# A change to a kernel

A Trainium2 kernel in Tile. Each change is traced through the code before it is run; then its result is given, and at the end why.

## The inputs

From the reference program:

~~~python
D_MODEL = 1024
BATCH = 1
SEQ = 512
DEPTH = 2
HEAD_DIM = 128
N_MEM_TOK = 256
MEM_HEADS = 4
MEM_W = MEM_HEADS * HEAD_DIM
A_GROUPS = ((128, 1), (512, 4), (2048, 16))
N_A_GROUPS = len(A_GROUPS)
A_HEADS = 8
A_W = A_HEADS * HEAD_DIM
B_Q_HEADS = 8
B_KV_HEADS = 2
B_GROUP = B_Q_HEADS // B_KV_HEADS
B_W = B_Q_HEADS * HEAD_DIM
B_KV_W = B_KV_HEADS * HEAD_DIM
MIX_W = A_W
BRANCH_W = MIX_W + MEM_W
IN_A = 3 * N_A_GROUPS * A_W + MEM_W + BRANCH_W
IN_B = B_W + 2 * B_KV_W + MEM_W + BRANCH_W
ROPE_THETA = 500000.0
ROT_DIM_A = HEAD_DIM // 4
AXIAL_THETA = 10000.0
GRID_W = 64
Q_BLOCK = 128
EPS = 1e-6
N_A = (DEPTH + 1) // 2
N_B = DEPTH // 2
kernel_name = 'hybrid_dilated_axial_gqa_encoder'
_drawn_inputs = setup_inputs
def setup_inputs(seed: int = 0) -> dict:
    key = jax.random.key(seed)
    ks = jax.random.split(key, 16)
    nrm = jax.random.normal
    f32 = jnp.float32
    return {
        'x': nrm(ks[0], (BATCH, SEQ, D_MODEL), f32),
        'mem': nrm(ks[1], (BATCH, N_MEM_TOK, D_MODEL), f32),
        'norm_g': 1.0 + 0.01 * nrm(ks[2], (DEPTH, D_MODEL), f32),
        'mem_norm_g': 1.0 + 0.01 * nrm(ks[3], (DEPTH, D_MODEL), f32),
        'w_mem_kv': nrm(ks[4], (DEPTH, D_MODEL, 2 * MEM_W), f32) * D_MODEL ** -0.5,
        'mem_qn_g': 1.0 + 0.01 * nrm(ks[5], (DEPTH, HEAD_DIM), f32),
        'mem_kn_g': 1.0 + 0.01 * nrm(ks[6], (DEPTH, HEAD_DIM), f32),
        'w_out': nrm(ks[7], (DEPTH, BRANCH_W, D_MODEL), f32) * BRANCH_W ** -0.5,
        'w_in_a': nrm(ks[8], (N_A, D_MODEL, IN_A), f32) * D_MODEL ** -0.5,
        'qn_a': 1.0 + 0.01 * nrm(ks[9], (N_A, N_A_GROUPS, HEAD_DIM), f32),
        'kn_a': 1.0 + 0.01 * nrm(ks[10], (N_A, N_A_GROUPS, HEAD_DIM), f32),
        'w_in_b': nrm(ks[11], (N_B, D_MODEL, IN_B), f32) * D_MODEL ** -0.5,
        'qn_b': 1.0 + 0.01 * nrm(ks[12], (N_B, HEAD_DIM), f32),
        'kn_b': 1.0 + 0.01 * nrm(ks[13], (N_B, HEAD_DIM), f32),
    }
def setup_inputs(seed=0):
    import zlib
    import numpy as np
    out = dict(_drawn_inputs(seed))
    spreads = {}
    factors = {'norm_g': 8.0,
     'mem_norm_g': 8.0,
     'mem_qn_g': 8.0,
     'mem_kn_g': 8.0,
     'qn_a': 8.0,
     'kn_a': 8.0,
     'qn_b': 8.0,
     'kn_b': 8.0}
    for name, (base, spread) in spreads.items():
        noise = np.random.default_rng([zlib.crc32(name.encode()), seed]).standard_normal(out[name].shape)
        drawn = base * np.exp(spread * noise) if base else spread * noise
        out[name] = __import__('jax').numpy.asarray(drawn.astype(out[name].dtype))
    for name, factor in factors.items():
        out[name] = (out[name] * factor).astype(out[name].dtype)
    return out
~~~

## The kernel

This version passes the check below. Parts that the changes do not touch are left out, as marked.

~~~python
import math
from contextlib import ExitStack
import numpy as np
import concourse.bass as bass
import concourse.tile as tile
from concourse import mybir
from concourse._compat import with_exitstack
F32 = mybir.dt.float32
F32R = mybir.dt.float32r
AF = mybir.ActivationFunctionType
ALU = mybir.AluOpType
AX = mybir.AxisListType
PSUM = bass.MemoryType.PSUM
DRAM = bass.MemoryType.DRAM
D, S, NM = 1024, 512, 256
EPS = 1e-6
QS = 128 ** -0.5
TCKW = {}
Y_POOL, Y2 = ("S4", "S3", "22"), 0
NBIG, NM4, NS2, SCRATCH = 7, 23, 13, 2048
RING, LEAD = 4, 2
LO_POOL, XW, BOTH = {"W1b": ("22",)}, (1, 2, 0, 5), False
BULK, ACTIVE, MEM_AT, SET_AT, WARM, MEM_B, PREP_Y, ACC_AT, PREP_B, HALF, SC_POOL, SET_B = 2, 2, 3, 15, 1, 12, 1, 4, 1, {"a": 3, "b": 3, "o": 0}, False, 11
MEM_STEP = 1, 1
MEM_D = 4
PD, W_EARLY = (1, 2, 1, 1), True
EO = 1, 2, 1, 1, 1
YB = (1, 2, 1)
G_POOL = ((), (0, 1))
Y = [3, 2, 2, 2, 3, 2, 2, 1, 1, 1]
A_ORDER = "01234567mab"
PLAN = ["W2"] + ["T2"] * 2 + ["W1", "W2s"] + ["W2" if c.isdigit() else "W1" for c in A_ORDER[1:]] + ["W2"] + ["O1"] * 2 + ["T2b"] * 2 + ["W1b"] * 7 + ["W2b"] + ["O1"] * 2
KEEP = {"T2": 6, "T2b": 4, "O1": 4, "W1": 8, "W2": 9, "W2s": 8, "W1b": 5, "W2b": 8}
class Driver:
    def __init__(self):
        self.slot = 0
        self.urgent = []
        self.bulk = []
        self.after = []
        self.first = []
    def spawn(self, gen, delay=0):
        self.urgent.append([self.slot + delay, gen])
    def later(self, gen, delay=0):
        self.bulk.append([self.slot + delay, gen])
    def late(self, f):
        self.after.append(f)
    def soon(self, f):
        self.first.append(f)
    def _begin(self):
        first, self.first = self.first, []
        for f in first:
            f()
    def _step(self, q, t):
        try:
            t[0] = self.slot + max(1, next(t[1]))
        except StopIteration:
            q.remove(t)
    def tick(self, bulk=None):
        self.slot += 1
        self._begin()
        for t in list(self.urgent):
            if t[0] <= self.slot:
                self._step(self.urgent, t)
        n = bulk or BULK
        for t in self.bulk[:ACTIVE]:
            if n and t[0] <= self.slot:
                self._step(self.bulk, t)
                n -= 1
        for f in self.after:
            f()
        self.after = []
    def half(self):
        self._begin()
        for t in self.bulk[:1]:
            if t[0] <= self.slot + 1:
                self._step(self.bulk, t)
        for f in self.after:
            f()
        self.after = []
    def drain(self):
        while self.urgent or self.bulk or self.first:
            self.tick(ACTIVE)
@with_exitstack
def trunk_kernel(ctx: ExitStack, tc: tile.TileContext, x, mem, wall, norm_g, mem_norm_g, gcol,
                 qn_a, kn_a, qn_b, kn_b, ident_d, mask_d, tab_a, tab_b, out):
    nc = tc.nc
    V, A, G, T = nc.vector, nc.scalar, nc.gpsimd, nc.tensor
    pool = ctx.enter_context(tc.tile_pool(name="pool", bufs=1))
    small = ctx.enter_context(tc.tile_pool(name="small", bufs=6))
    psum = ctx.enter_context(tc.tile_pool(name="psum", bufs=4, space=PSUM))
    dram = ctx.enter_context(tc.tile_pool(name="dram", bufs=4, space=DRAM))
    ctx.enter_context(tc.manual_schedule())
    drv = Driver()
    def big(dt=F32, name="big"):
        return pool.tile([128, 2048], dt, tag="big", name=name, bufs=NBIG)
    def m4(dt=F32, name="m4"):
        return pool.tile([128, 1024], dt, tag="m4", name=name, bufs=NM4)
    def s2(dt=F32, name="s2"):
        return pool.tile([128, 512], dt, tag="s2", name=name, bufs=NS2)
    def pj(name="pj"):
        return psum.tile([128, 512], F32, tag="pj", name=name, bufs=4)
    def at(name="at"):
        return psum.tile([128, 512], F32, tag="at", name=name, bufs=4)
    def sm(n, name):
        return small.tile([128, n], F32, tag="sm%d" % n, name=name)
    def split(hi, lo, src, act=True):
        if act:
            A.copy(hi, src)
        else:
            V.tensor_copy(hi, src)
        V.tensor_tensor(lo, src, hi.bitcast(F32), ALU.subtract)
    def mm3(o, lh, ll, rh, rl, start, stop):
        T.matmul(o, lh, rh, start=start, stop=False, skip_group_check=True)
        T.matmul(o, lh, rl, start=False, stop=False, skip_group_check=True)
        T.matmul(o, ll, rh, start=False, stop=stop, skip_group_check=True)
    ORDER = ("21", "11", "T1", "T2", "22", "T3", "T4")
    SUMS = {"T1": ("12", "11", None), "T2": ("22", "T1", "T1"), "T3": ("22", "12", "12"), "T4": ("21", "T2", "21")}
    GROUPS = {"T2": (2, 2), "T2b": (2, 2), "O1": (1, 4)}
    class Weights:
        def __init__(self):
            self.items, self.last, self.need, self.allocs, self.sums = [], [], [], [], []
            d = g = 0
            for c, kind in enumerate(PLAN):
                base = len(self.items)
                if kind in GROUPS:
                    units, nb = GROUPS[kind]
                    for u in range(units):
                        for x in (2 * u, 2 * u + 1):
                            self.items.append((c, "P", x))
                            self.last.append(g + (u + 1) * nb - 1)
                            self.allocs.append(((c, "P", x), d, kind))
                            d += 1
                        self.need += [base + 2 * u + 2] * nb
                    g += units * nb
                else:
                    n = 1 if kind in ("W1", "W1b") else 2
                    for i, k in enumerate(ORDER):
                        for x in range(n):
                            self.items.append((c, k, x))
                            self.last.append(g)
                            self.need.append(len(self.items))
                            g += 1
                    a = []
                    for k in ("21", "11", "12", "22"):
                        for x in range(n):
                            a.append(((c, k, x), d, kind))
                            d += 1
                    if n == 2:
                        a.insert(6, ((c, "T1", 0), None, kind))
                        a.insert(8, ((c, "T1", 1), None, kind))
                    else:
                        a += [((c, k, 0), None, kind) for k in ("T1", "T2")]
                    self.allocs += a
                    for k in ("T1", "T2", "T3", "T4"):
                        for x in range(n):
                            s, t, o = SUMS[k]
# ... lines 157 to 177 left out
        def use(self, key):
            r = self.root.get(key, key)
            self.users[r] -= 1
            if not self.users[r]:
                self.live -= 1
        def alloc(self):
            key, d, kind = self.allocs.pop(0)
            self.live += 1
            self.tile[key] = m4(name="wl")
            self.at[key] = self.g
            return key, d
        def dma(self, most=9):
            while self.allocs and self.allocs[0][1] is not None and self.live < KEEP[self.allocs[0][2]] and most:
                most -= 1
                key, d = self.alloc()
                nc.sync.dma_start(self.tile[key], wall[d])
        def ripe(self, key, force):
            return key in self.tile and (force or self.g - self.at[key] >= (LEAD if key[1][0] != "T" else 1))
        def sum(self, force=False, want=None):
            for n, (key, s, t, o) in enumerate(self.sums[:12]):
                if want and key != want:
                    continue
                if not (self.ripe(s, force) and self.ripe(t, force)):
                    continue
                if o is None and (self.allocs[0][0] != key or self.live >= KEEP[self.allocs[0][2]]):
                    continue
                if o in self.is_item and o not in self.lo_done:
                    continue
                if key[1] == "T3" and (key[0], "T1", key[2]) not in self.at:
                    continue
                if o is None:
# ... lines 209 to 215 left out
                self.sums.pop(n)
                return True
            return False
        def hi(self, force=False):
            i = self.n_hi
            if i >= len(self.items) or not self.ripe(self.items[i], force):
                return False
            if i >= RING and self.last[i - RING] > self.g:
                return False
            self.n_hi += 1
            wh = pool.tile([128, 1024], F32R, tag="wh", name="wh", bufs=RING)
            wo = pool.tile([128, 1024], F32R, tag="wo", name="wo", bufs=RING)
            A.copy(wh, self.tile[self.items[i]])
            self.hi_at.append(self.g)
            self.op.append((wh, wo))
            return True
        def lo(self):
            i = self.n_lo
            self.n_lo += 1
            wh, wo = self.op[i]
            (G if self.items[i][1] in LO_POOL.get(PLAN[self.items[i][0]], "") else V).tensor_tensor(wo, self.tile[self.items[i]], wh.bitcast(F32), ALU.subtract)
            self.lo_done.add(self.items[i])
            self.use(self.items[i])
        def ready(self, n):
            while self.n_lo < n:
                if self.n_hi == self.n_lo:
                    key = self.items[self.n_hi]
                    if key not in self.tile:
                        self.dma()
                    if key not in self.tile:
                        assert self.sum(True, key), (self.g, key)
                    assert self.hi(True), (self.g, key)
                self.lo()
        def advance(self):
            self.g += 1
            if self.n_lo < self.n_hi and self.hi_at[self.n_lo] < self.g:
                self.lo()
            self.sum()
            self.hi()
            self.dma()
            if self.g + 1 < len(self.need):
                self.ready(self.need[self.g + 1])
        def take(self):
            assert self.n_lo > self.taken, (self.g, self.taken)
            self.taken += 1
            return self.op[self.taken - 1]
    W = Weights()
    def chunk(units, nb, group, evac):
        ps = [None] * nb
        for u in range(units):
            w = []
            for h, l in (W.take(), W.take()):
                w += [(h[:, k * 512:(k + 1) * 512], l[:, k * 512:(k + 1) * 512]) for k in range(2)]
            for b in range(nb):
                if u == 0:
                    ps[b] = pj()
                group(w, u, b, ps[b])
                W.advance()
                if u == units - 1:
                    drv.spawn(evac(b, ps[b]), 2)
                drv.tick()
    n_half = [0]
    PRODUCTS = (("12", 0, True), ("11", 1, True), ("S1", 0, True), ("S2", 1, False), ("S4", 0, False), ("S3", 1, False), ("22", 0, True))
    def s_chunk(n, act, ev, tokens=True, pre=None, half=False):
        units, per = n // 256, 1024 // n
        bank, snap = [None, None], {}
        def keep(name, u, b):
            t = snap[name, u] = s2(name="sn")
            A.copy(t, b)
            yield 1
            if name == "s3":
                c = snap["s5", u]
                G.tensor_tensor(c, t, c, ALU.add)
                yield 2
                yield from ev("22", u, c)
        def add(q, name, u, b):
            t = snap[name, u]
            V.tensor_tensor(t, b, t, ALU.add)
            yield 1
            yield from ev(q, u, t)
        after = ((keep, "z"), (add, "11", "z"), (keep, "s5"), (keep, "s2"), (add, "12", "s2"), (keep, "s3"), (add, "21", "s3"))
        for i, (a, s, fresh) in enumerate(PRODUCTS):
            while a not in act:
                drv.tick()
            if fresh:
                bank[s] = [pj() for _ in range(units)]
            for x in range(units):
                wh, wo = [t.rearrange("p (k c) -> p k c", c=n) for t in W.take()]
                ah, al = act[a][:, 0], act[a][:, 1]
                for b in range(2):
                    if pre and i == x == 0 and b:
                        pre()
                    if half and b:
                        n_half[0] += 1
                        if n_half[0] % half == 0:
                            drv.half()
                    o = bank[s][b] if units == 2 else bank[s][0][:, b * 256:(b + 1) * 256]
                    bs = slice(b * 128, (b + 1) * 128)
                    for k in range(per):
                        kk = x * per + k
                        st, sp = fresh and kk == 0 and (units == 2 or b == 0), kk == 3
                        if tokens:
                            mm3(o, ah[:, kk, bs], al[:, kk, bs], wh[:, k], wo[:, k], st, sp)
                        else:
                            mm3(o, wh[:, k, bs], wo[:, k, bs], ah[:, kk], al[:, kk], st, sp)
                W.advance()
                if x == units - 1:
                    f, *arg = after[i]
                    for u in range(units):
                        d = 2 if f is keep else 2 + u + (units == 1 and i == 6)
                        drv.spawn(f(*arg, u, bank[s][u]), d)
                drv.tick()
    def rstd_of(ss, n):
        r = sm(n, "rstd")
        e = sm(n, "mse")
        G.tensor_scalar(e, ss, EPS, None, ALU.add)
        G.tensor_tensor(r, e, half[:, 0:n], ALU.pow)
        return r
    ident = pool.tile([128, 128], F32, name="ident")
    gc = pool.tile([128, 10], F32, name="gc")
    gk = pool.tile([128, 3], F32, name="gk")
    tabs = pool.tile([128, 2048], F32, tag="tabs", name="tabs", bufs=1)
    mask = tabs[:, 0:512]
    ropeA = tabs[:, 512:2048].rearrange("p (c b s e) -> p c b s e", c=2, b=4, s=6)
    half = pool.tile([128, 8], F32, name="half")
    ones = pool.tile([1, 128], F32, name="ones")
    V.memset(half, -0.5)
    V.memset(ones, 1.0)
    A.activation(small.tile([128, 1], F32, tag="sm1", name="warm"), half[:, 0:1], AF.Exp)
    class Act:
        def __init__(self, n):
            per = 1024 // n
            self.tiles = [[m4(F32R, "act").rearrange("p (k t) -> p k t", k=per) for _ in range(8 // per)] for _ in range(2)]
            self.part = [[t[:, k] for t in ts for k in range(per)] for ts in self.tiles]
            self.per = per
        def block(self, part, j, cs):
            return self.tiles[part][4 * j // self.per][:, 4 * j % self.per:4 * j % self.per + 4, cs]
    def norm_1(xb, both=False):
        ss = sm(2, "ss")
        for j in range(2):
            jk = s2(name="sq")
            if both and j:
                V.tensor_tensor_reduce(jk, xb[j], xb[j], 1.0 / 1024.0, 0.0, ALU.mult, ALU.add, ss[:, j:j + 1])
            else:
                A.activation(jk, xb[j], AF.Square, scale=1.0 / 32.0, accum_out=ss[:, j:j + 1])
        r, e = sm(1, "rstd"), sm(1, "mse")
        G.tensor_tensor(e, ss[:, 0:1], ss[:, 1:2], ALU.add)
        return rstd_of(e, 1)
    def norm_2(xb, r, row, js=(0, 1)):
        for j in js:
            V.scalar_tensor_tensor(xb[j], xb[j], r, row[j], ALU.mult, ALU.mult)
    def turn4(src, hi, lo, mid=None):
        p = at("xT")
        for k in range(4):
            T.transpose(p[:, k * 128:(k + 1) * 128], src[:, k * 128:(k + 1) * 128], ident)
        if mid:
            mid()
        split(hi, lo, p.rearrange("p (k t) -> p k t", k=4))
    def norm_3(xb, dst, c0, j):
        cs = slice(c0, c0 + 128)
        turn4(xb[j], dst.block(0, j, cs), dst.block(1, j, cs))
    def nat(b):
        return lambda act, p, k: act.part[p][k][:, b * 128:(b + 1) * 128]
    NAT = [nat(b) for b in range(4)]
    def proj_t(act, sels, evac):
        def group(w, u, b, p):
            for k in range(4):
                kk = 4 * u + k
                mm3(p, sels[b](act, 0, kk), sels[b](act, 1, kk), w[k][0], w[k][1], kk == 0, kk == 7)
        chunk(2, len(sels), group, evac)
    def put_h(H, k, c, src, *mid):
        if k not in H:
            H[k] = big(F32R, "h" + k).rearrange("p (a k t) -> p a k t", a=2, k=4)
        cs = slice(c * 128, (c + 1) * 128)
        turn4(src, H[k][:, 0, :, cs], H[k][:, 1, :, cs], *mid)
    def sum_h(low):
        s1 = s2(name="xs1")
        V.tensor_tensor(s1, low[0], low[1], ALU.add)
        return s1
    def sums_h(H, top, low, c, s1, sums):
        (a11, a12), a21 = top, low[0]
        s2_, s4 = s2(name="xs2"), s2(name="xs4")
        put_h(H, "S1", c, s1)
        V.tensor_tensor(s2_, s1, a11, ALU.subtract)
        G.tensor_tensor(a21, a11, a21, ALU.subtract)
        G.tensor_tensor(s4, a12, s2_, ALU.subtract)
        sums.append((s2_, s4, a21, low[1]))
    def rest_h(H, sums, d=1):
        for i, k in enumerate(("S2", "S4", "S3", "22")):
            for c in range(2):
                put_h(H, k, c, sums[c][i])
            yield d
    def head_sq(p, n=4):
        ss = sm(n, "hss")
        for j in range(n):
            jk = small.tile([128, 128], F32, tag="junk", name="junk", bufs=2)
            A.activation(jk, p[:, j * 128:(j + 1) * 128], AF.Square, scale=QS, accum_out=ss[:, j:j + 1])
        return rstd_of(ss, n)
    def head_mul(p, r, n=4, dst=None):
        xn = (s2(name="xn") if dst is None else dst).rearrange("p (a b) -> p a b", a=4)
        V.tensor_tensor(xn[:, 0:n], p.rearrange("p (a b) -> p a b", a=4)[:, 0:n],
                        r[:, 0:n, None].to_broadcast([128, n, 128]), ALU.mult)
        return xn
    def transpose4(xn, n=4):
        p = at("qT")
        for j in range(n):
            T.transpose(p[:, j * 128:(j + 1) * 128], xn[:, j, :], ident)
        return p.rearrange("p (a b) -> p a b", a=4)
    gq_m = [gc[:, 6 + i:7 + i] for i in range(2)]
    gk_m = [gc[:, 8 + i:9 + i] for i in range(2)]
    def halves(t):
        return [t[:, 0:512], t[:, 512:1024]]
    def row_load(name, src):
        t = m4(name="row")
        nc.sync.dma_start(t, src.to_broadcast([128, D]))
        rows[name] = halves(t)
    def row_bank(name, times=1):
        r = [at("row") for _ in range(2)]
        for j in (1, 0):
            for _ in range(times):
                T.matmul(r[j], ones, rows[name][j][0:1, :], start=True, stop=True)
        return r
    Ms = {}
    def mem_norm(layer):
        row_load("m", mem_norm_g[layer:layer + 1, :])
        t = [m4(name="m") for _ in range(2)]
        for b in range(2):
            nc.sync.dma_start(t[b], mem[b * 128:(b + 1) * 128])
        t = [halves(v) for v in t]
        yield MEM_D
        n = [norm_1(t[0])]
        yield 1
        n.append(norm_1(t[1]))
        norm_2(t[0], n[0], rows["m"])
        yield 1
        norm_2(t[1], n[1], rows["m"])
        M = Act(NM)
        for b in range(2):
            for j in range(2):
                norm_3(t[b], M, b * 128, j)
            yield 1
        Ms[layer] = M
    def put_norm(q, gain, hi, lo):
        drv.late(lambda: A.activation(hi, q, AF.Copy, scale=gain))
        drv.soon(lambda: V.scalar_tensor_tensor(lo, q, gain, hi.bitcast(F32), ALU.mult, ALU.subtract))
        yield 1
    def mem_kv(layer, M):
        kt_ = [m4(F32R, "kmT").rearrange("p (h t) -> p h t", h=4) for _ in range(2)]
        vt_ = [m4(F32R, "vm").rearrange("p (b e) -> p b e", b=2) for _ in range(2)]
        def ev_k(b, p):
            r = head_sq(p)
            yield 1
            xn = head_mul(p, r)
            yield 1
            q = transpose4(xn)
            cs = slice(b * 128, (b + 1) * 128)
            yield from put_norm(q, gk_m[layer], kt_[0][:, :, cs], kt_[1][:, :, cs])
        def ev_v(b, p):
            A.copy(vt_[0][:, b], p)
            yield 1
            V.tensor_tensor(vt_[1][:, b], p, vt_[0][:, b].bitcast(F32), ALU.subtract)
        proj_t(M, NAT[:2], ev_k)
        proj_t(M, NAT[:2], ev_v)
        return kt_, vt_
    def pipeline(n, *stages, ready=None, step=1):
        last = max(k for k, _, _ in stages)
        for t in range(n + last):
            while ready and t < n and not ready(t):
                yield 1
            for k, f, late in stages:
                if 0 <= t - k < n:
                    if late:
                        drv.late(lambda f=f, i=t - k: f(i))
                    else:
                        f(t - k)
            yield step
    def mem_attn(qm, km, vm, put, step):
        sc, pr, pts, tp, oo = {}, {}, {}, {}, {}
        def score(i):
            h, b2 = divmod(i, 2)
            sp = sc[i] = at("sm").rearrange("p (b k) -> p b k", b=2)
            for j in range(2):
                cs = slice((2 * b2 + j) * 128, (2 * b2 + j + 1) * 128)
                mm3(sp[:, j, :], qm[h // 2][0][:, h % 2, cs], qm[h // 2][1][:, h % 2, cs], km[0][:, h, :], km[1][:, h, :], True, True)
        def top(i):
            pr[i] = (sm(2, "nmm"), sm(2, "denm"), s2(name="pm").rearrange("p (b k) -> p b k", b=2))
            V.tensor_reduce(pr[i][0], sc[i], axis=AX.X, op=ALU.max, negate=True)
        def exps(i):
            nm, den, pp = pr[i]
            sp = sc.pop(i)
            for j in range(2):
                A.activation(pp[:, j], sp[:, j], AF.Exp, bias=nm[:, j:j + 1], accum_out=den[:, j:j + 1])
        def scale(i):
            _, den, pp = pr[i]
            rd = sm(2, "rdm")
            V.reciprocal(rd, den)
            for j in range(2):
                V.tensor_scalar(pp[:, j], pp[:, j], rd[:, j:j + 1], 0.5, ALU.mult, ALU.mult)
        def turn(i):
            pp = pr.pop(i)[2]
            pt2 = m4(F32R, "pmT").rearrange("p (a k q) -> p a k q", a=2, k=2)
            pts[i] = [pt2[:, 0], pt2[:, 1]]
            pt = tp[i] = at("pmt").rearrange("p (k q) -> p k q", k=2)
            for k in range(2):
                for j in range(2):
                    T.transpose(pt[:, k, j * 128:(j + 1) * 128], pp[:, j, k * 128:(k + 1) * 128], ident)
        def hi(i):
            A.copy(pts[i][0], tp[i])
        def lo(i):
            V.tensor_tensor(pts[i][1], tp.pop(i), pts[i][0].bitcast(F32), ALU.subtract)
        def pv(i):
            h, b2 = divmod(i, 2)
            p = pts.pop(i)
            if b2 == 0:
                oo[h] = at("om")
            for k in range(2):
                hs = slice(h * 128, (h + 1) * 128)
                mm3(oo[h][:, b2 * 256:b2 * 256 + 256], vm[0][:, k, hs], vm[1][:, k, hs], p[0][:, k], p[1][:, k],
                    k == 0, k == 1)
        def out_(i):
            h, b2 = divmod(i, 2)
            if b2:
                os = put(h)
                A.copy(os, oo.pop(h))
                put(h, os)
        yield from pipeline(8, (0, score, 0), (4, pv, 0), (3, turn, 0), (2, scale, 0), (1, exps, 0),
                            (0, top, 1), (3, hi, 1), (3, lo, 1), (4, out_, 1), step=step)
    def out_rest(ys, acc, done, evac):
        for n in range(2):
            def group(w, u, b, p):
                cs = slice(b * 128, (b + 1) * 128)
                while any(y is None for y in ys):
                    drv.tick()
                for k in range(4):
                    mm3(p, ys[k][0][:, cs], ys[k][1][:, cs], w[k][0], w[k][1], k == 0, k == 3)
            def ev(b, p, n=n):
                V.tensor_tensor(acc[b][n], p, acc[b][n], ALU.add)
                yield 1
                while (n, b) not in done:
                    yield 1
                yield from evac(n, b, acc[b])
            chunk(1, 4, group, ev)
    def gates(od, o_done, on_pool):
        ys, yf, y_done, YW = [None] * 4, [None, None], set(), {}
        def gate(H, first, g, half=False):
# ... lines 561 to 563 left out
            def ev(q, u, t):
                i, j = int(q[0]) - 1, int(q[1]) - 1
                h0, ts = first + 2 * j, slice(i * 256, (i + 1) * 256)
                def load():
                    o = s2(name="og")
                    nc.sync.dma_start(o.rearrange("p (h t) -> p h t", h=2), od[h0:h0 + 2, :, ts].rearrange("h p t -> p h t"))
                    return o
# ... lines 571 to 573 left out
                yield 1
                V.scalar_tensor_tensor(t, th, 1.0, t, ALU.add, ALU.mult)
                yield 1
                if not o:
                    while not {h0, h0 + 1} <= o_done:
                        yield 1
                    o = load()
                    yield 1
                E = G if g in on_pool else V
                if g < 2:
                    E.tensor_tensor(yf[g][j][:, i * 512:(i + 1) * 512], t, o, ALU.mult)
                    y_done.add((g, i, j))
                    return
                E.tensor_tensor(t, t, o, ALU.mult)
                yield 1
                tv = t.rearrange("p (h t) -> p h t", h=2)
                A.copy(yt[j][0][:, :, ts], tv)
                yield 1
                V.tensor_tensor(yt[j][1][:, :, ts], tv, yt[j][0][:, :, ts].bitcast(F32), ALU.subtract)
                y_done.add((g, i, j))
                if {(2, 0, j), (2, 1, j)} <= y_done:
                    for k in range(2):
                        ys[2 * j + k] = (yt[j][0][:, k], yt[j][1][:, k])
            s_chunk(256, H, ev, tokens=False, half=half)
        def prep_y():
            def wait(*gi):
                while not {(g, i, j) for g, i in gi for j in range(2)} <= y_done:
                    yield 1
            def put(k, src):
                t = big(F32R, "y" + k)
                for j in range(2):
                    js = slice(j * 512, (j + 1) * 512)
                    lo = t[:, 1024 + j * 512:1024 + (j + 1) * 512]
                    A.copy(t[:, js], src[j])
                    (G if k in Y_POOL else V).tensor_tensor(lo, src[j], t[:, js].bitcast(F32), ALU.subtract)
                YW[k] = t.rearrange("p (a k t) -> p a k t", a=2, k=4)
            while None in yf:
                yield 1
            a11, a21, a12, a22 = [[yf[g][j][:, i * 512:(i + 1) * 512] for j in range(2)] for g in range(2) for i in range(2)]
            yield from wait((1, 0))
            put("12", a12)
            yield 1
            yield from wait((0, 0))
            put("11", a11)
            yield 1
            yield from wait((0, 1), (1, 1))
            s1 = [s2(name="ys") for _ in range(2)]
            s2_ = [s2(name="ys") for _ in range(2)]
            for j in range(2):
                V.tensor_tensor(s1[j], a21[j], a22[j], ALU.add)
            for j in range(2):
                (V if Y2 == 0 else G).tensor_tensor(s2_[j], s1[j], a11[j], ALU.subtract)
            yield 1
            put("S1", s1)
            yield 1
            put("S2", s2_)
            for j in range(2):
                G.tensor_tensor(a12[j], a12[j], s2_[j], ALU.subtract)
            for j in range(2):
                G.tensor_tensor(a21[j], a11[j], a21[j], ALU.subtract)
            yield 1
            for k, src in (("S4", a12), ("S3", a21), ("22", a22)):
                put(k, src)
                yield 1
        return gate, prep_y, YW, ys
    def out_proj(YW, ys, src, evac, tiles, half=False):
        acc, done = {}, set()
        def load():
            for i in range(2):
                for u, t in enumerate(tiles()):
                    nc.sync.dma_start(t, src[2 * i + u])
                    acc[2 * i + u] = halves(t)
                yield 2
        def ev(q, u, t):
            b, n = 2 * (int(q[0]) - 1) + u, int(q[1]) - 1
            while b not in acc:
                yield 1
            V.tensor_tensor(acc[b][n], t, acc[b][n], ALU.add)
            done.add((n, b))
        drv.spawn(load(), ACC_AT)
        s_chunk(512, YW, ev, half=half)
        out_rest(ys, acc, done, evac)
    xv = x.rearrange("(p c) d -> c p d", c=4)
    xt = [m4(name="x") for _ in range(4)]
    rows = {}
    nc.scalar.dma_start(ident, ident_d)
    row0 = m4(name="row0")[0:1, :]
    nc.sync.dma_start(row0, norm_g[0:1, :])
    rows["x0"] = halves(row0)
    for c, n in enumerate(XW):
        nc.sync.dma_start(xt[c], xv[c])
        W.dma(n)
    tabA = s2(name="tabA")[:, 0:256].rearrange("p (b c d) -> p b c d", b=2, c=4)
    grA = s2(name="grA")[:, 0:192].rearrange("p (s c) -> p s c", s=6)
    nc.sync.dma_start(gc, gcol)
    nc.sync.dma_start(mask, mask_d)
    nc.sync.dma_start(tabA, tab_a.rearrange("p (b c d) -> p b c d", b=2, c=4))
    nc.sync.dma_start(grA[:, 0:3], qn_a[0:1, :, 0:32].to_broadcast([128, 3, 32]))
    nc.sync.dma_start(grA[:, 3:6], kn_a[0:1, :, 0:32].to_broadcast([128, 3, 32]))
    H, H2 = {}, {}
    xb = [halves(t) for t in xt]
    nst = {}
    def prep():
        s1, sums = [], []
        for c in range(2):
            norm_2(xb[2 + c], nst[2 + c], first)
            s1.append(sum_h(xb[2 + c]))
        for c in range(2):
            yield PD[1 + c]
            sums_h(H, xb[c], xb[2 + c], c, s1[c], sums)
        yield PD[3]
        yield from rest_h(H, sums)
    def setup():
        V.tensor_tensor(gk, gc[:, 0:3], gc[:, 3:6], ALU.mult)
        V.tensor_scalar(gk, gk, QS, None, ALU.mult)
        V.tensor_scalar(gc[:, 6:8], gc[:, 6:8], QS, None, ALU.mult)
        V.memset(gk[0:32, :], 1.0)
        V.tensor_scalar(grA[:, 0:3], grA[:, 0:3], QS, None, ALU.mult)
        yield 1
        for cs_ in range(2):
            G.tensor_tensor(ropeA[:, cs_], tabA[:, cs_, :, None, :].to_broadcast([128, 4, 6, 32]),
                            grA[:, None].to_broadcast([128, 4, 6, 32]), ALU.mult)
            yield 1
    first = row_bank("x0", WARM)
    nst[0] = norm_1(xb[0], True)
    W.hi(True)
    norm_2(xb[0], nst[0], first, (1,))
    def mid():
        W.lo()
        nst[1] = norm_1(xb[1], BOTH)
    put_h(H, "12", 0, xb[0][1], mid)
    if W_EARLY:
        W.hi(True)
    norm_2(xb[1], nst[1], first, (1,))
    norm_2(xb[0], nst[0], first, (0,))
    norm_2(xb[1], nst[1], first, (0,))
    def second():
        put_h(H, "12", 1, xb[1][1])
        if not W_EARLY:
            W.hi(True)
        put_h(H, "11", 0, xb[0][0])
        nst[2] = norm_1(xb[2], BOTH)
        W.lo()
        put_h(H, "11", 1, xb[1][0])
        W.hi(True)
        nst[3] = norm_1(xb[3], BOTH)
    drv.spawn(prep(), PD[0])
    drv.spawn(setup(), SET_AT)
    v0d = dram.tile([S, D], F32, name="v0d", bufs=1)
    v0w = v0d.rearrange("(p c) d -> c p d", c=4)
    def ev_v0(q, u, t):
        i, j = int(q[0]) - 1, int(q[1]) - 1
        nc.sync.dma_start(v0w[2 * i + u][:, j * 512:(j + 1) * 512], t)
        yield 1
    drv.spawn(mem_norm(0), MEM_AT)
    s_chunk(512, H, ev_v0, pre=second)
    km, vm = mem_kv(0, Ms[0])
    od = dram.tile([12, 128, S], F32, name="od", bufs=1)
    o_done = set()
    def put_od(i, t=None):
        if t is None:
            return s2(name="o")
        nc.sync.dma_start(od[i], t)
        o_done.add(i)
    qm = [[m4(F32R, "qm").rearrange("p (h t) -> p h t", h=2) for _ in range(2)] for _ in range(2)]
    seen = [0]
    def ev_qm(q, u, t):
        i, j = int(q[0]) - 1, int(q[1]) - 1
        r = head_sq(t)
        yield 1
        head_mul(t, r, dst=t)
        yield 1
        p = at("qT")
        for n in range(4):
            T.transpose(p[:, n * 128:(n + 1) * 128], t[:, (n % 2 * 2 + n // 2) * 128:(n % 2 * 2 + n // 2 + 1) * 128], ident)
        p = p.rearrange("p (h t) -> p h t", h=2)
        hi, lo = [v[:, :, i * 256:(i + 1) * 256] for v in qm[j]]
        yield from put_norm(p, gq_m[0], hi, lo)
        seen[0] += 1
    s_chunk(256, H, ev_qm)
    def mem_a():
        while seen[0] < 4:
            yield 1
        yield from mem_attn(qm, km, vm, lambda h, t=None: put_od(8 + h, t), MEM_STEP[0])
    drv.later(mem_a())
    def head_chunk(h):
        qk0 = m4(name="qk0").rearrange("p (a t) -> p a t", a=2)
        qs = m4(name="qs").rearrange("p (a t) -> p a t", a=2)
        ks = m4(name="ks").rearrange("p (a t) -> p a t", a=2)
        v12 = m4(name="v12").rearrange("p (b a e) -> p b a e", b=4, a=2)
        n_done = [0]
        def ev(q, u, t):
            i, j = int(q[0]) - 1, int(q[1]) - 1
            b = 2 * i + u
            n, s0 = (2, 4) if j else (4, 0)
            r = head_sq(t, n)
            if j:
                A.copy(v12[:, b], t[:, 256:512].rearrange("p (a e) -> p a e", a=2))
            yield Y[0]
            xn = head_mul(t, r, n, dst=t)
            ta = small.tile([128, 4, 32], F32, tag="ta", name="ta", bufs=2)
            tb_ = small.tile([128, 4, 32], F32, tag="tb", name="tb", bufs=2)
            G.tensor_tensor(ta[:, 0:n], xn[:, 0:n, 0:32], ropeA[:, 0, b, s0:s0 + n], ALU.mult)
            G.tensor_tensor(tb_[:, 0:n], xn[:, 0:n, 0:32], ropeA[:, 1, b, s0:s0 + n], ALU.mult)
            yield Y[1]
            V.tensor_tensor(xn[:, 0:n, 0:16], ta[:, 0:n, 0:16], tb_[:, 0:n, 16:32], ALU.subtract)
            V.tensor_tensor(xn[:, 0:n, 16:32], ta[:, 0:n, 16:32], tb_[:, 0:n, 0:16], ALU.add)
            yield Y[2]
            p = transpose4(xn, n)
            cs = slice(b * 128, (b + 1) * 128)
            def put():
                if j:
                    A.activation(ks[:, 0, cs], p[:, 0], AF.Copy, scale=gk[:, 1:2])
                    V.tensor_scalar(ks[:, 1, cs], p[:, 1], gk[:, 2:3], None, ALU.mult)
                else:
                    A.copy(qs[:, :, cs], p[:, 1:3])
                    A.copy(qk0[:, 0].rearrange("p (a c) -> p c a", c=4)[:, b], p[:, 0])
                    V.tensor_scalar(qk0[:, 1].rearrange("p (a c) -> p c a", c=4)[:, b], p[:, 3], gk[:, 0:1], None, ALU.mult)
                n_done[0] += 1
            drv.late(put)
        s_chunk(512, H, ev)
        return qk0, qs, ks, v12, n_done
    MB = 3.0e38
    def attn_a(h, qk0, qs, ks, v12, n_done):
        while n_done[0] < 8:
            yield 1
        st = small.tile([128, 2, 2, 4], F32, tag="st", name="st", bufs=2)
        prob = [m4(name="p").rearrange("p (b k) -> p b k", b=4) for _ in range(2)]
        todo = []
        def exps():
            for o, b, c0, c1 in todo:
                A.activation(prob[o][:, b, c0:c1], prob[o][:, b, c0:c1], AF.Exp, bias=st[:, o, 0, b:b + 1],
                             scale=-1.0, accum_out=st[:, o, 1, b:b + 1])
            todo.clear()
        v0 = s2(name="v0").rearrange("p (b e) -> p b e", b=4)
        hs = slice(h * 128, (h + 1) * 128)
        nc.sync.dma_start(v0[:, 1:4], v0d[64:448, hs].rearrange("(b p) e -> p b e", p=128))
        nc.sync.dma_start(v0[0:64, 0], v0d[448:512, hs])
        nc.sync.dma_start(v0[64:128, 0], v0d[0:64, hs])
        G.memset(prob[0][:, 0, 0:64], 0.0)
        G.memset(prob[0][:, 3, 192:256], 0.0)
        for o in range(2):
            new = []
            for b2 in range(2):
                sp = at("sa").rearrange("p (b k) -> p b k", b=2)
                mine = []
                for i in range(2):
                    b = 2 * b2 + i
                    cs = slice(b * 128, (b + 1) * 128)
                    if o == 0:
                        lo, hi = max(0, 128 * b - 64), min(S, 128 * b + 192)
                        c0 = lo - (128 * b - 64)
                        c1 = c0 + hi - lo
                        T.matmul(sp[:, i, c0:c1], qk0[:, 0, cs], qk0[:, 1, lo:hi], start=True, stop=True, skip_group_check=True)
                    else:
                        c0, c1 = 0, 256
                        for gg in range(2):
                            T.matmul(sp[:, i, gg * 128:(gg + 1) * 128], qs[:, gg, cs], ks[:, gg, cs],
                                     start=True, stop=True, skip_group_check=True)
                    mine.append((o, b, c0, c1))
                def top(mine=mine, sp=sp):
                    for i, (o, b, c0, c1) in enumerate(mine):
                        V.tensor_tensor_reduce(prob[o][:, b, c0:c1], sp[:, i, c0:c1], mask[:, o * 256 + c0:o * 256 + c1],
                                               -1.0, MB, ALU.add, ALU.min, st[:, o, 0, b:b + 1])
# ... lines 838 to 845 left out
        ds = dram.tile([S, 2, 2], F32, name="ds")
        nat_v = ds.rearrange("(b p) o s -> p b o s", b=4)
        str_v = ds.rearrange("(p b) o s -> p b o s", b=4)
        stp = small.tile([128, 2, 4, 2], F32, tag="stp", name="stp", bufs=2)
        oth = small.tile([128, 2, 4, 2], F32, tag="oth", name="oth", bufs=2)
# ... lines 851 to 862 left out
        d = small.tile([128, 2, 8], F32, tag="d", name="d", bufs=2)
        V.tensor_tensor(d[:, 0], nm, own[:, :, 0], ALU.subtract)
        V.tensor_tensor(d[:, 1], nm, oth_[:, :, 0], ALU.subtract)
        e = small.tile([128, 2, 8], F32, tag="e", name="e", bufs=2)
        A.activation(e, d, AF.Exp)
        yield Y[5]
        w = small.tile([128, 2, 8], F32, tag="w", name="w", bufs=2)
# ... lines 870 to 875 left out
        c = small.tile([128, 2, 4], F32, tag="c", name="c", bufs=2)
# ... lines 877 to 880 left out
        def scale(o):
            for b in range(4):
                c0, c1 = (64 if o == 0 and b == 0 else 0), (192 if o == 0 and b == 3 else 256)
                V.tensor_scalar(prob[o][:, b, c0:c1], prob[o][:, b, c0:c1], c[:, o, b:b + 1], 0.5, ALU.mult, ALU.mult)
        def turn(o):
            pts[o] = m4(name="pT").rearrange("p (k t) -> p k t", k=2)
            for k in range(2):
                pt = at("pt")
                for b in range(4):
                    T.transpose(pt[:, b * 128:(b + 1) * 128], prob[o][:, b, k * 128:(k + 1) * 128], ident)
                drv.late(lambda pt=pt, k=k: A.copy(pts[o][:, k], pt) if k == 0 else V.tensor_copy(pts[o][:, k], pt))
        def pv(o):
            oo = at("oo")
            for b in range(4):
                cs = slice(b * 128, (b + 1) * 128)
                for k in range(2):
                    lhs = v0[:, (b + k) % 4] if o == 0 else v12[:, b, k]
                    T.matmul(oo[:, cs], lhs, pts[o][:, k, cs], start=(k == 0), stop=(k == 1), skip_group_check=True)
            def comb():
                if o:
                    A.copy(rs, oo)
                else:
                    V.tensor_tensor(rs.rearrange("p (b a) -> p b a", b=4), oo.rearrange("p (a b) -> p b a", b=4),
                                    rs.rearrange("p (b a) -> p b a", b=4), ALU.add)
# ... lines 905 to 925 left out
    x1d = dram.tile([4, 128, D], F32, name="x1d", bufs=1)
    row_load("x1", norm_g[1:2, :])
    x1b, sums_b = {}, []
    def ev_o(n, b, x1):
        if n:
# ... lines 931 to 937 left out
            if b < 2:
                put_h(H2, "12", b, x1[1])
                put_h(H2, "11", b, x1[0])
            else:
                s1 = sum_h(x1)
# ... lines 943 to 949 left out
    ropeB = pool.tile([128, 2048], F32, tag="tabs", name="tabs", bufs=1).rearrange("p (a c b e) -> p a c b e", a=2, c=2, b=4)
# ... lines 951 to 955 left out
    def setup_b():
        V.tensor_scalar(grB[:, 0], grB[:, 0], QS, None, ALU.mult)
        for qk in range(2):
            for cs_ in range(2):
                G.tensor_tensor(ropeB[:, qk, cs_].rearrange("p b (h e) -> p b h e", h=2),
                                tb_raw[:, cs_, :, None, :].to_broadcast([128, 4, 2, 64]),
                                grB[:, qk].rearrange("p (h e) -> p h e", h=2)[:, None].to_broadcast([128, 4, 2, 64]), ALU.mult)
        yield 1
    drv.spawn(setup_b(), SET_B)
    od_b = dram.tile([12, 128, S], F32, name="odb", bufs=1)
    o_done_b = set()
    def put_ob(i, t=None):
        if t is None:
            return s2(name="o")
        nc.sync.dma_start(od_b[i], t)
        o_done_b.add(i)
    def turn_h(t):
        p = at("qT")
        for n in range(4):
            m = n % 2 * 2 + n // 2
            T.transpose(p[:, n * 128:(n + 1) * 128], t[:, m * 128:(m + 1) * 128], ident)
        return p.rearrange("p (h t) -> p h t", h=2)
# ... lines 978 to 980 left out
    def ev_qmb(q, u, t):
        i, j = int(q[0]) - 1, int(q[1]) - 1
        r = head_sq(t)
        yield 1
        head_mul(t, r, dst=t)
        yield 1
        p = turn_h(t)
        hi, lo = [v[:, :, i * 256:(i + 1) * 256] for v in qm_b[j]]
        yield from put_norm(p, gq_m[1], hi, lo)
        seen_b[0] += 1
    s_chunk(256, H2, ev_qmb)
    def mem_b():
        while seen_b[0] < 4:
            yield 1
        yield from mem_attn(qm_b, km, vm, lambda h, t=None: put_ob(8 + h, t), MEM_STEP[1])
    drv.later(mem_b())
    def rope_b(t, qk, i):
        def v(x):
            return x.rearrange("p (b h e) -> p b h e", b=2, h=2)
        ta, sb = s2(name="ta"), s2(name="sb")
        V.tensor_tensor(v(ta), v(t), ropeB[:, qk, 0, 2 * i:2 * i + 2, None, :].to_broadcast([128, 2, 2, 128]), ALU.mult)
        G.tensor_tensor(v(sb), v(t), ropeB[:, qk, 1, 2 * i:2 * i + 2, None, :].to_broadcast([128, 2, 2, 128]), ALU.mult)
        yield YB[1]
        x, ta, sb = [y.rearrange("p (a e) -> p a e", a=4) for y in (t, ta, sb)]
        V.tensor_tensor(x[:, :, 0:64], ta[:, :, 0:64], sb[:, :, 64:128], ALU.subtract)
        V.tensor_tensor(x[:, :, 64:128], ta[:, :, 64:128], sb[:, :, 0:64], ALU.add)
        yield YB[2]
    def ev_rot(t, qk, i, hi, lo):
        r = head_sq(t)
        yield YB[0]
        head_mul(t, r, dst=t)
        yield from rope_b(t, qk, i)
        p = turn_h(t)
        drv.late(lambda: A.copy(hi, p))
        drv.soon(lambda: V.tensor_tensor(lo, p, hi.bitcast(F32), ALU.subtract))
        yield 1
# ... lines 1017 to 1019 left out
    def ev_kv(q, u, t):
        i, j = int(q[0]) - 1, int(q[1]) - 1
        if j:
            hi, lo = [v[:, 2 * i:2 * i + 2] for v in vb]
            tv = t.rearrange("p (b e) -> p b e", b=2)
            A.copy(hi, tv)
            yield 1
            V.tensor_tensor(lo, tv, hi.bitcast(F32), ALU.subtract)
        else:
            yield from ev_rot(t, 1, i, *[v[:, :, i * 256:(i + 1) * 256] for v in kbT])
        n_rot[0] += 1
    s_chunk(256, H2, ev_kv, half=HALF.get("kv"))
    qs_b = []
    def attn_b():
        sc, pr, pts, tp, rs, oo = {}, {}, {}, {}, {}, {}
        def score(i):
            h, b = divmod(i, 4)
            qh, ql = qs_b[h // 4]
            cs = slice(b * 128, (b + 1) * 128)
            sc[i] = at("sb")
            mm3(sc[i], qh[h % 4 // 2][:, h % 2, cs], ql[h % 4 // 2][:, h % 2, cs], kbT[0][:, h // 4], kbT[1][:, h // 4], True, True)
        def top(i):
            pr[i] = sm(1, "nmb"), sm(1, "denb"), s2(name="pb")
            V.tensor_reduce(pr[i][0], sc[i], axis=AX.X, op=ALU.max, negate=True)
        def exps(i):
            nm, den, pp = pr[i]
            A.activation(pp, sc.pop(i), AF.Exp, bias=nm, accum_out=den)
        def scale(i):
            _, den, pp = pr[i]
            rd = sm(1, "rdb")
            V.reciprocal(rd, den)
            (G if SC_POOL else V).tensor_scalar(pp, pp, rd, 0.5, ALU.mult, ALU.mult)
        def turn(i):
            b2, j = divmod(i, 2)
            pp = pr.pop(i)[2]
            if j == 0:
                pts[b2] = [m4(F32R, "pbT").rearrange("p (k q) -> p k q", k=4) for _ in range(2)]
            tp[i] = at("ptb").rearrange("p (k q) -> p k q", k=4)
            for k in range(4):
                T.transpose(tp[i][:, k, :], pp[:, k * 128:(k + 1) * 128], ident)
        def hi(i):
            b2, j = divmod(i, 2)
            A.copy(pts[b2][0][:, :, j * 128:(j + 1) * 128], tp[i])
        def lo(i):
            b2, j = divmod(i, 2)
            qs = slice(j * 128, (j + 1) * 128)
            V.tensor_tensor(pts[b2][1][:, :, qs], tp.pop(i), pts[b2][0][:, :, qs].bitcast(F32), ALU.subtract)
        def pv(i):
            h, b = divmod(i, 4)
            if b % 2:
                pT = pts.pop(i // 2)
                o = oo[i] = at("ob")[:, 0:256]
                es = slice(h // 4 * 128, h // 4 * 128 + 128)
                for k in range(4):
                    mm3(o, vb[0][:, k, es], vb[1][:, k, es], pT[0][:, k], pT[1][:, k], k == 0, k == 3)
        def out_(i):
            h, b = divmod(i, 4)
            if b == 1:
                rs[h] = put_ob(h)
            if b % 2:
                A.copy(rs[h][:, (b - 1) * 128:(b + 1) * 128], oo.pop(i))
            if b == 3:
                put_ob(h, rs[h])
# ... lines 1083 to 1087 left out
        def ev_q(q, u, t, qh=qh, ql=ql):
            i, j = int(q[0]) - 1, int(q[1]) - 1
            yield from ev_rot(t, 0, i, *[v[j][:, :, i * 256:(i + 1) * 256] for v in (qh, ql)])
            n_rot[0] += 1
# ... lines 1092 to 1101 left out
    def ev_o2(n, b, o):
        nc.scalar.dma_start(ov[b][:, n * 512:(n + 1) * 512], o[n])
        yield 1
    def acc_b():
        t = big(name="acc")
        return t[:, 0:1024], t[:, 1024:2048]
    out_proj(YW, ys, x1d, ev_o2, acc_b, HALF.get("o"))
    drv.drain()
def _pieces(w):
    k = w.shape[0]
    return w.reshape(k // 256, 2, 128, 512).transpose(0, 2, 1, 3).reshape(k // 256, 128, 1024)
def _quarters(w):
    n = w.shape[1] // 2
    return [w[r * 512:(r + 1) * 512, c * n:(c + 1) * n].reshape(n // 256, 1024 // n, 128, n).transpose(0, 2, 1, 3).reshape(-1, 128, 1024)
            for r, c in ((1, 0), (0, 0), (0, 1), (1, 1))]
# ... lines 1117 to 1119 left out
    def cols(w, *starts, n=512):
        out.append(_pieces(np.concatenate([w[:, s:s + n] for s in starts], axis=1)))
    def w_o(w):
        out.extend(_quarters(np.concatenate([w[1024:1536], w[0:512]], axis=0)))
        cols(w[512:1024], 0)
        cols(w[512:1024], 512)
# ... lines 1126 to 1144 left out
    def inv(dim, theta):
        e = -np.arange(0, dim, 2, dtype=np.float32) / np.float32(dim)
        return (np.float64(theta) ** e.astype(np.float64)).astype(np.float32)
# ... lines 1148 to 1164 left out
def _arrays(inputs):
    f = {k: np.asarray(v) for k, v in inputs.items()}
    ident, mask, tab_a, tab_b = _constants()
    gcol = np.stack([f["qn_a"][0, 0], f["qn_a"][0, 1], f["qn_a"][0, 2], f["kn_a"][0, 0], f["kn_a"][0, 1], f["kn_a"][0, 2],
                     f["mem_qn_g"][0], f["mem_qn_g"][1], f["mem_kn_g"][0], f["mem_kn_g"][1]], axis=1)
    return {
        "x": f["x"][0], "mem": f["mem"][0],
        "wall": _weights(f["w_in_a"], f["w_in_b"], f["w_mem_kv"], f["w_out"]),
        "norm_g": f["norm_g"], "mem_norm_g": f["mem_norm_g"], "gcol": np.ascontiguousarray(gcol),
        "qn_a": f["qn_a"], "kn_a": f["kn_a"], "qn_b": f["qn_b"], "kn_b": f["kn_b"],
        "ident": ident, "mask": mask, "tab_a": tab_a, "tab_b": tab_b,
    }
def kernel(**inputs):
    import concourse.bacc as _bacc
    from concourse.bass_utils import run_bass_kernel_spmd as _run
    nc = _bacc.Bacc("TRN2", target_bir_lowering=False, num_devices=1, dynamic_dma_scratch_size=SCRATCH)
    arrays, args = {}, []
    for name, a in _arrays(inputs).items():
        a = np.ascontiguousarray(a)
        arrays[f"in_{name}_dram"] = a
        args.append(nc.dram_tensor(f"in_{name}_dram", a.shape, mybir.dt.from_np(a.dtype), kind="ExternalInput").ap())
    args.append(nc.dram_tensor("out_0_dram", (S, D), F32, kind="ExternalOutput").ap())
# ... lines 1187 to 1191 left out
~~~

## The check

Each version is built for the chip and then run in the instruction-level simulator with its race detector on. The run must end, and the outputs must be finite and agree with the reference within bounds. A version can fail by a data race, a semaphore race, a deadlock, NaN or inf, wrong values, a read of memory that it has not written, or a refusal by the build. The simulator fills memory that was never written with NaN and refuses most reads of bytes that still belong to an earlier tile. Tile gives a tile its slot at its first write; tiles of one tag take their slots in the order in which the code first writes them, while other ready work may be reordered; a deadlock over slots is found when the kernel is built.

## Change 1, to the kernel above

~~~diff
--- before.py
+++ after.py
@@ -23,7 +23,7 @@
 BULK, ACTIVE, MEM_AT, SET_AT, WARM, MEM_B, PREP_Y, ACC_AT, PREP_B, HALF, SC_POOL, SET_B = 2, 2, 3, 15, 1, 12, 1, 4, 1, {"a": 3, "b": 3, "o": 0}, False, 11
 MEM_STEP = 1, 1
 MEM_D = 4
-PD, W_EARLY = (1, 2, 1, 1), True
+PD, W_EARLY = (1, 2, 2, 2), True
 EO = 1, 2, 1, 1, 1
 YB = (1, 2, 1)
 G_POOL = ((), (0, 1))
~~~

### Trace

1. The diff has one hunk: `PD, W_EARLY = (1, 2, 1, 1), True` becomes `(1, 2, 2, 2), True`. PD[2] and PD[3] go from 1 to 2. PD is read in `drv.spawn(prep(), PD[0])`, in `yield PD[1 + c]` and in `yield PD[3]`. It moves when `sums_h` for c=1 and `rest_h` are emitted, touching the "big" tiles H["S1"], H["S2"] and later, s2 tiles xs1/xs2/xs4, and "at" banks used by `turn4`. No shape, tag or index changes.

2. Driver arithmetic. `_step` sets `t[0] = self.slot + max(1, next(t[1]))`, and `tick` raises `slot` first, then steps each urgent task with `t[0] <= self.slot`. prep is spawned at slot 0 with delay 1, so its entry is due at slot 1. Nothing ticks between that spawn and `s_chunk(512, H, ev_v0, pre=second)`: `mem_norm(0)` is only spawned.

3. Ticks of the consumer. With n=512, `units, per = 2, 2`, so each product runs x=0 and x=1 and ticks once after each. `half` is False, so no `drv.half()` runs. `second` and `W.advance()` do not tick.

4. Old values, first trips. Product "12": x=0, tick to slot 1, and prep runs norm_2 and sum_h for blocks 2 and 3, yields 2, due 3. x=1, tick to slot 2. Product "11": x=0, tick to slot 3, and prep runs `sums_h` c=0, yields 1, due 4. x=1, tick to slot 4, and prep runs `sums_h` c=1. Product "S1" is then emitted with both column blocks written.

5. New values. Slots 1 to 3 are the same, but at slot 3 prep yields PD[2]=2, so c=1 is due at slot 5. The tick to slot 4 after "11", x=1 does not step prep. Product "S1" starts at slot 4. The question is whether anything holds it until c=1 exists.

6. The only guard is `while a not in act: drv.tick()`. `put_h` does `if k not in H: H[k] = big(...)` on its first call, at c=0 in slot 3, so "S1" is already in H and the loop makes no extra tick. The guard tests the key, not the two blocks.

7. Reads. For "S1", x=0, b=0 the slice is `bs = slice(0, 128)`, written by c=0. For b=1 it is `slice(128, 256)`: `mm3(o, ah[:, kk, bs], al[:, kk, bs], ...)` reads H["S1"][:, 0, kk, 128:256] and [:, 1, kk, 128:256] for kk=0 and 1. The writer of those columns is `put_h(H, "S1", 1, s1)`, whose `split` does `A.copy(hi, src)` and `V.tensor_tensor(lo, ...)`. It is emitted only in the tick to slot 5, which follows x=0.

8. Could dependency tracking rescue this? Dependencies follow the order in which the code traces accesses. The matmul comes first and finds no earlier writer of columns 128:256; the later copy becomes a write after a read, so it waits for the matmul. The order is therefore fixed the wrong way round.

9. What lies in those bytes? H["12"], H["11"] and H["S1"] are the first three tiles of tag "big", with `NBIG` = 7 slots, so S1's slot has had no earlier tile. The columns hold never-written memory, filled with NaN. The result would go into bank[1][1], a product that accumulates on "11" because "S1" has fresh=True only for its own banks: the table says `("S1", 0, True)`, so it is bank[0][1], freshly taken. That corrects the bank named; the read is unaffected. x=1 (kk=2 and 3) comes after the tick to slot 5 and finds c=1 written.

10. PD[3]=2: `sums_h` c=1 at slot 5 makes `rest_h` due at slot 7. Product "S1" ends at slot 6; "S2" is not in H, so the guard ticks to 7, where `rest_h` puts both c before it yields. "S4" arrives at slot 8 and "S3" at 9, "22" at 10; each is written for both blocks in one step. The consumer reaches "S4" at slot 9 at the earliest. PD[3] alone closes as harmless.

11. Slots of s2: the delay keeps xs1 of c=1 one tick longer, next to tabA, grA, xs2, xs4 and two "sn" tiles. That is about seven long-lived of 13, so no wait cycle shows.

12. Weighing: PD[2] makes the S1, b=1 matmuls of x=0 read columns before their only writer, on every schedule, in the first projection. NaN in v0 would be the consequence, but the cause met first is a read of memory never written. The forecast is failure by that read.

Verdict before the run: it reads memory that it has not written, or goes out of bounds (chance of passing: 3 in 100).

### Result

The version read memory that it had not written, or went out of bounds.

~~~text
RuntimeError: Attempt to read data for sbuf tensor hS1_272 (id: 70) accessed memory that's uninitialized
~~~

## Trying a fix

Steps 5 to 8 found this fault: the uninitialized `hS1_272` is H["S1"], whose columns 128:256 get their only write from c=1 at slot 5, after the x=0 matmuls. A repair can hide "S1" from the guard until both blocks exist; `sums_h` serves H and likely H2.

~~~diff
--- before.py
+++ after.py
@@ -396,5 +396,7 @@
         (a11, a12), a21 = top, low[0]
         s2_, s4 = s2(name="xs2"), s2(name="xs4")
-        put_h(H, "S1", c, s1)
+        put_h(H, "S1part", c, s1)
+        if c:
+            H["S1"] = H.pop("S1part")
         V.tensor_tensor(s2_, s1, a11, ALU.subtract)
         G.tensor_tensor(a21, a11, a21, ALU.subtract)
~~~

The key "S1" now appears only in the tick to slot 5, so the guard adds one tick and every S1 matmul is traced after both blocks are written. From "S2" on, the slots match step 10. The new risk is the shift of mem_norm against the weights: at slot 9 about 20 of 23 m4 tiles are live (4 x, 9 weights, 3 mem, 4 M), and s2 stays below 13. A left-out user of the key during H2 is unlikely. Chance of passing: 87 in 100.

The patched version passed the check.

The run confirms that both delays can stay once the guard waits for both blocks of "S1"; the patched version was not run on a chip. The patch cures the fault. It gives up the start of "S1" at slot 4: one added tick moves it to slot 5. The pass does not confirm the slot counts of the forecast. The patch's count of four x tiles at slot 9 is too high: in the printed lines `sums_h` reads xt[0] and xt[1] for the last time at slots 3 and 5, so only xt[2] and xt[3] are still needed, and about 18 m4 tiles are live at most. That `sums_h` also serves H2 is a guess at left-out lines. The guard still tests only the key for "12" and "11", a place to mend if their writes are ever delayed.

## Why change 1 failed

The deciding rule is Tile's: dependencies follow the traced order, so a reader traced before the only writer of its columns cannot wait for it. Before the change, PD[2] = 1 put c=1 at slot 4, in the last tick before "S1" began. That timing alone protected the second block; `while a not in act: drv.tick()` would have passed without it. A chip (not run) would multiply stale SBUF bytes into v0: real harm.

The trace in hindsight. Steps 5 to 8 decided it, and recounted they hold, as do slots 7 to 10 in step 10.

Step 9 contains a false clause: "bank[1][1], a product that accumulates". The entry `("S1", 0, True)` takes fresh banks, so it is bank[0][1]; the same step corrects this.

Step 11's seven fits slot 4 alone and is an estimate; it counts one xs2 and one xs4, while from slot 5 there are two of each, which PD[3] holds until slots 7 and 8. The patched version passed with PD[3] = 2, which bears out that this delay is harmless beside the patch, but no run tested PD[3] alone, and the pass does not confirm the slot count. No step needed left-out lines.

To carry over. When a delay between two partial writers of a tile changes, count the ticks until the reader, and check whether the reader's guard tests that all parts are written or only that the tile's key exists.
